# A change to a kernel

A Trainium2 kernel in raw Bass. Each change is traced through the code before it is run; then its result is given, and at the end why.

## The inputs

From the reference program:

~~~python
D_MODEL = 1024
BATCH = 1
SEQ = 512
DEPTH = 1
HG_HEADS = 4
HG_DIM = 128
HG_WIDTH = HG_HEADS * HG_DIM
HG_CHUNK = 64
AT_HEADS = 8
AT_KV_GROUPS = 2
AT_HEAD_DIM = 64
AT_WIDTH = AT_HEADS * AT_HEAD_DIM
AT_KV_WIDTH = AT_KV_GROUPS * AT_HEAD_DIM
Q_LORA = 256
IDX_HEADS = 8
IDX_DIM = 64
TOPK_MAX = 256
Q_BLOCK = 128
REL_BUCKETS = 32
REL_MAX_DIST = 128
D_FF = 4 * D_MODEL
EPS = 1e-6
IN_WIDTHS = (HG_WIDTH, HG_WIDTH, HG_WIDTH, HG_WIDTH,
             Q_LORA, AT_KV_WIDTH, AT_KV_WIDTH,
             IDX_DIM, IDX_HEADS,
             D_MODEL, D_MODEL)
IN_COLS = sum(IN_WIDTHS)
kernel_name = "hybrid_hgrn2_dsa_gated_block"
_drawn_inputs = setup_inputs
def setup_inputs(seed: int = 0) -> dict:
    key = jax.random.key(seed)
    ks = jax.random.split(key, 20)
    f32 = jnp.float32
    def w(k, shape, fan_in):
        return jax.random.normal(k, shape, f32) * (fan_in ** -0.5)
    def gain(k, shape):
        return 1.0 + 0.02 * jax.random.normal(k, shape, f32)
    return {
        "x": jax.random.normal(ks[0], (BATCH, SEQ, D_MODEL), f32),
        "attn_norm_g": gain(ks[1], (DEPTH, D_MODEL)),
        "w_in": w(ks[2], (DEPTH, D_MODEL, IN_COLS), D_MODEL),
        "hgrn_lb_logits": jax.random.normal(ks[3], (DEPTH + 1, HG_WIDTH), f32),
        "hgrn_norm_g": gain(ks[4], (DEPTH, HG_WIDTH)),
        "w_up_hgrn": w(ks[5], (DEPTH, HG_WIDTH, D_MODEL), HG_WIDTH),
        "q_norm_g": gain(ks[6], (DEPTH, Q_LORA)),
        "w_uq": w(ks[7], (DEPTH, Q_LORA, AT_WIDTH), Q_LORA),
        "w_iq": w(ks[8], (DEPTH, Q_LORA, IDX_HEADS * IDX_DIM), Q_LORA),
        "idx_k_norm_g": gain(ks[9], (DEPTH, IDX_DIM)),
        "idx_k_norm_b": 0.02 * jax.random.normal(ks[10], (DEPTH, IDX_DIM), f32),
        "rel_bias": 0.5 * jax.random.normal(ks[11], (REL_BUCKETS, AT_HEADS), f32),
        "w_up_attn": w(ks[12], (DEPTH, AT_WIDTH, D_MODEL), AT_WIDTH),
        "w_o": w(ks[13], (DEPTH, D_MODEL, D_MODEL), D_MODEL),
        "mlp_norm_g": gain(ks[14], (DEPTH, D_MODEL)),
        "w_mlp_in": w(ks[15], (DEPTH, D_MODEL, D_FF), D_MODEL),
        "w_mlp_out": w(ks[16], (DEPTH, D_FF, D_MODEL), D_FF),
        "final_norm_g": gain(ks[17], (D_MODEL,)),
    }
def setup_inputs(seed=0):
    import zlib
    import numpy as np
    out = dict(_drawn_inputs(seed))
    spreads = {}
    factors = {'hgrn_norm_g': 8.0,
     'q_norm_g': 6.429,
     'idx_k_norm_g': 6.682,
     'idx_k_norm_b': 7.197,
     'mlp_norm_g': 3.286,
     'final_norm_g': 2.863}
    for name, (base, spread) in spreads.items():
        noise = np.random.default_rng([zlib.crc32(name.encode()), seed]).standard_normal(out[name].shape)
        drawn = base * np.exp(spread * noise) if base else spread * noise
        out[name] = __import__('jax').numpy.asarray(drawn.astype(out[name].dtype))
    for name, factor in factors.items():
        out[name] = (out[name] * factor).astype(out[name].dtype)
    return out
~~~

## The kernel

This version passes the check below. Parts that the changes do not touch are left out, as marked.

~~~python
from contextlib import ExitStack
import numpy as np
import concourse.bass as bass
from concourse import mybir
F32 = mybir.dt.float32
F32R = mybir.dt.float32r
I32 = mybir.dt.int32
ALU = mybir.AluOpType
ACT = mybir.ActivationFunctionType
AX = mybir.AxisListType
P = 128
T = 512
D = 1024
NT = T // P
KD_ = D // P
# ... lines 16 to 19 left out
AH, DH = 8, 64
GR = 2
QL = 256
IH = 8
TOPK = 128
BUCKETS = 32
F = 4 * D
# ... lines 27 to 30 left out
SLAB = 1024
SLOTS = 4
AHEAD = 3
PLAN = ([("hf", j) for j in range(4)] + [("hq", j) for j in range(4)] + [("c0", j) for j in range(4)]
        + [("c1", 0)] + [("hi", j) for j in range(4)] + [("iq", 0)]
        + [("hg", j) for j in range(4)] + [("uq", 0)] + [("ga", j) for j in range(8)] + [("ua", j) for j in range(4)]
        + [("gb", j) for j in range(8)] + [("ub", j) for j in range(4)] + [("wo", j) for j in range(8)])
NPLAN = len(PLAN)
FB = 512
NFB = F // FB
PER_FB = 8
NSLAB = NPLAN + NFB * PER_FB
AT_SLAB = {k: n for n, k in reversed(list(enumerate(PLAN)))}
K_IDENT, K_MASK, K_RESET, K_CAUSAL = 0, P, P + LEVELS * 64, P + LEVELS * 64 + T
K_FLIP = K_CAUSAL + P
# ... lines 46 to 51 stand in the diff
def build(nc, x, slabs, vecs, consts, onehot, rel_bias, final_g, out):
    with ExitStack() as ctx:
        at = [0]
        base = 16512
        def place(name, off_kb, cols, dt=F32, rows=P):
            return nc.alloc_sbuf_tensor_at(name, [rows, cols], dt, offset=base + int(off_kb * 1024))
        def sem(name):
            return ctx.enter_context(nc.semaphore(name))
        raw = [place(f"raw{s}", 4 * s, SLAB) for s in range(SLOTS)]
        whi = [place(f"whi{s}", 16 + 4 * s, SLAB, F32R) for s in range(SLOTS)]
        wlo = [place(f"wlo{s}", 32 + 4 * s, SLAB, F32R) for s in range(SLOTS)]
        hTh = place("hTh", 48, KD_ * T, F32R)
        hTl = place("hTl", 64, KD_ * T, F32R)
# ... lines 65 to 108 left out
        thb = place("thb", 153, KD_ * T)
        mxh = place("mxh", 88, KD_ * T, F32R)
        mxl = place("mxl", 129, KD_ * T, F32R)
        y = place("y", 153, NT * D)
        ys = place("ys", 113, NT * D)
# ... lines 114 to 120 stand in the diff
        ssq, rsq = small[:, 8:12], small[:, 12:16]
        mv, rik = small[:, 16:24], small[:, 24:28]
        wix = small[:, 28:60]
# ... lines 124 to 134 left out
        ssg, r2y = small[:, 242:246], small[:, 246:250]
        ident = cst[:, K_IDENT:K_IDENT + P]
        reset = cst[:, K_RESET:K_RESET + T]
        causal = cst[:, K_CAUSAL:K_CAUSAL + P]
        flip = cst[:, K_FLIP:K_FLIP + P]
# ... lines 140 to 145 stand in the diff
        const_in, fg_in, y_in, out_done = sem("const_in"), sem("fg_in"), sem("y_in"), sem("out_done")
        ident_in, vec_in = sem("ident_in"), sem("vec_in")
        x_in = [sem(f"x_in{t}") for t in range(NT)]
        names = ("sq_done rs_done xn_done hTh_done cqn_done kd_done stat_done mv_done ikn_done wix_done "
                 "cqh_done acc_done causal_done max_done rep_done am_done lbd_done lbs_done lb_done ghg_done "
# ... lines 151 to 157 stand in the diff
        uses = [0] * 8
        def take(b):
            uses[b] += 1
            return b, uses[b] - 1
        tiles = {}
        for n, (kind, j) in enumerate(PLAN):
            if kind in ("c0", "hi", "hg") and j == 0 or kind == "wo" and j % 4 == 0:
                tiles[n] = [None] * NT
            elif kind in ("c0", "hi", "hg", "wo"):
                tiles[n] = n - 1 if isinstance(tiles[n - 1], list) else tiles[n - 1]
            elif kind == "c1":
                tiles[n] = "side"
            elif kind in ("hf", "hq", "ga", "gb"):
# ... lines 171 to 187 left out
        PRO = 1
        tiles = {n: v if v == "side" else [(b, u + PRO) for b, u in v] for n, v in tiles.items()}
# ... lines 190 to 197 left out
        n_hq, n_hi, n_hg, n_ga, n_ua, n_gb, n_ub, n_wo = (
# ... lines 199 to 221 left out
        L_DIAG = 2
# ... lines 223 to 256 left out
        for n in range(NPLAN):
            if n == n_c1:
                c1_bank = nextb()
            for s in side[n]:
# ... lines 261 to 266 left out
                elif s[0] == "top":
# ... lines 268 to 271 left out
        mlp_bank = [(b, PRO + proj_use[b] if b < 4 else uses[b]) for b in range(8)]
        assert len({PRO + v for v in proj_use}) == 1
        MLP_K = [4, 0, 5, 6, 7, 1, 2, 3]
        MB = PRO + proj_use[0] + 1
        MB2 = [uses[4 + t] + 1 for t in range(NT)]
        by_count, seen = {}, 0
        for n, (kind, j) in enumerate(PLAN):
            if kind in ("c0", "hi", "hg", "wo") and j % 4 != 3:
# ... lines 280 to 303 stand in the diff
        SC_OFF = [0, 128, 384, 768]
        def sc_of(i):
            return sc[:, SC_OFF[i]:SC_OFF[i] + W_of(i)]
# ... lines 307 to 310 left out
        def slab_view(t, s, kt):
            return t[s][:, :].rearrange("p (k c) -> p k c", k=kt)
        hTh3 = hTh[:, :].rearrange("p (k t) -> p k t", k=KD_)
        hTl3 = hTl[:, :].rearrange("p (k t) -> p k t", k=KD_)
        cqh3 = cqh[:, :].rearrange("p (k t) -> p k t", k=2)
        cql3 = cql[:, :].rearrange("p (k t) -> p k t", k=2)
        oah3 = oah[:, :].rearrange("p (k t) -> p k t", k=HG)
        oal3 = oal[:, :].rearrange("p (k t) -> p k t", k=HG)
        obh3 = obh[:, :].rearrange("p (k t) -> p k t", k=4)
# ... lines 320 to 325 stand in the diff
        kd5 = kd[:, :].rearrange("p (t g u d) -> p t g u d", t=NT, g=GR, u=2)
        ikn4 = ikn[:, :].rearrange("p (t u d) -> p t u d", t=NT, u=2)
        iks3 = iks[:, :].rearrange("p (t c) -> p t c", t=NT)
# ... lines 329 to 332 left out
        y3 = y[:, :].rearrange("p (t c) -> p t c", t=NT)
        ys3 = ys[:, :].rearrange("p (t c) -> p t c", t=NT)
        xs3 = xs[:, :].rearrange("p (t c) -> p t c", t=NT)
        tha3 = tha[:, :].rearrange("p (m t) -> p m t", m=KD_)
        thb3 = thb[:, :].rearrange("p (m t) -> p m t", m=KD_)
# ... lines 338 to 350 left out
        @block.sync
        def _(sp):
            sp.dma_start(ident, consts[:, K_IDENT:K_IDENT + P]).then_inc(ident_in, 16)
# ... lines 354 to 366 stand in the diff
            sp.dma_start(oneh[:, :], onehot).then_inc(const_in, 16)
            sp.dma_start(rb[:, :], rel_bias).then_inc(const_in, 16)
            for n in range(SLOTS, NPLAN):
                load(n)
                if n == n_hf + 8:
                    for b, u in BK["bias_rows",]:
                        sp.wait_ge(free[b], u + 1)
# ... lines 374 to 382 stand in the diff
                sp.dma_start(out_t[t][:, c], ys3[:, t, c]).then_inc(out_done, 16)
            sp.wait_ge(out_done, 16 * len(parts_out))
        @block.gpsimd
        def _(pool):
            pg = [0]
            def chain(ins):
                pg[0] += 1
                ins.then_inc(S["pool_step"], 1)
                pool.wait_ge(S["pool_step"], pg[0])
            def rsqrt_mean(dst, src, n, width):
                chain(pool.tensor_scalar(dst, src, 1.0 / width, EPS, ALU.mult, ALU.add))
# ... lines 394 to 399 left out
            def do_side(s):
                if s[0] == "prep":
                    pool.wait_ge(S["sq_done"], SQ_CQ + NT)
                    rsqrt_mean(rsq, ssq, NT, QL).then_inc(S["rq_done"], 1)
                    for g in range(GR):
                        src = c03[:, :, QL + DH * g:QL + DH * g + DH].unsqueeze(2).to_broadcast([P, NT, 2, DH])
                        pool.tensor_copy(kd5[:, :, g], src).then_inc(S["kd_done"], 1)
                    pool.wait_ge(S["mv_done"], NT)
                    mv3 = mv.rearrange("p (t c) -> p t c", c=2)
                    rsqrt_mean(rik, mv3[:, :, 1], NT, 1).then_inc(S["rik_done"], 1)
# ... lines 410 to 420 left out
                if s[0] == "attn" and s[1] < NU:
                    u = s[1]
                    i, h = units[u]
                    if u == 0:
# ... lines 425 to 427 left out
                        pool.wait_ge(full[b], n_ + 1)
# ... lines 429 to 435 left out
                    if far:
                        pool.tensor_scalar(bm[u % 2][:, 0:far], sc_of(i)[:, 0:far], bt3[:, h, 0:1], None, ALU.add)
                    pool.tensor_tensor(bm[u % 2][:, far:w], bt3[:, h, WIN - (w - far):WIN], sc_of(i)[:, far:w],
                                       ALU.add).then_inc(S["bm_done"], 1)
# ... lines 440 to 448 stand in the diff
                chain(pool.tensor_tensor(ssf[:, c], ssf[:, c], ssg[:, c], ALU.add))
# ... lines 450 to 461 stand in the diff
            squares = [0]
            def square(src, width, acc):
# ... lines 464 to 466 left out
                act.activation(junk[:, 0:width], src, ACT.Square, accum_out=acc).then_inc(S["sq_done"], 1)
# ... lines 468 to 470 left out
            hi(0)
            act.wait_ge(vec_in, 16)
            for k in range(KD_):
                act.wait_ge(full[k], 1)
# ... lines 475 to 480 left out
            def copy_out(dst, bu, signal, **kw):
                wait_full(bu)
                act.activation(dst, bank[bu[0]][:, :], kw.pop("func", ACT.Copy), **kw).then_inc(S[signal], 1)
            def evict(n):
# ... lines 485 to 502 left out
                if kind in ("iq", "uq"):
                    dst, w, scale, signal = ((iqs_h, TI, 1.0, "iqh_done") if kind == "iq" else
# ... lines 505 to 543 left out
            def do_side(s):
# ... lines 545 to 604 left out
                if k == "bt":
                    wait_full(BK["out", NT - 1][0])
                    act.wait_ge(S["scr_done"], 16)
                    src = bass.AP(tensor=scratch.tensor, offset=0, ap=[[1, P], [BT_LEN, AH], [1, WIN]])
# ... lines 609 to 620 left out
                if k == "attn":
                    u = s[1]
                    bq, btp, bv = BK[s]
                    if btp is not None:
# ... lines 625 to 629 left out
                        act.activation(et[v % 2][:, 0:W_of(i)], bank[6][:, 0:W_of(i)],
                                       ACT.Copy).then_inc(free[6], 1)
# ... lines 632 to 640 left out
            for n in range(NPLAN):
                hi(n + AHEAD)
# ... lines 643 to 648 left out
            for k in MLP_K:
                copy_out(hTh3[:, k, :], mlp_bank[k], "hTh_done", scale=vec[:, V_MLP + k:V_MLP + k + 1])
            for t in range(NT):
# ... lines 652 to 678 stand in the diff
                dve.wait_ge(full[bu[0]], bu[1] + 1)
            for t in range(NT):
                dve.wait_ge(S["rs_done"], t + 1)
                dve.tensor_scalar(xs3[:, t, :], xs3[:, t, :], rsx[:, t:t + 1], None,
                                  ALU.mult).then_inc(S["xn_done"], 1)
            lo(0)
            dve.wait_ge(vec_in, 16)
            dve.tensor_tensor(lbd, vec[:, V_LB0:V_LB0 + 4], vec[:, V_LB1:V_LB1 + 4],
                              ALU.subtract).then_inc(S["lbd_done"], 1)
            dve.tensor_scalar(ghg, vec[:, V_HG:V_HG + 4], 0.5, None, ALU.mult).then_inc(S["ghg_done"], 1)
            def lo_scaled(dst, bu, scale, hi_ap, hi_sem, val):
                dve.wait_ge(S[hi_sem], val)
                dve.scalar_tensor_tensor(out=dst, in0=bank[bu[0]][:, :], scalar=scale, in1=hi_ap.bitcast(F32),
                                         op0=ALU.mult, op1=ALU.subtract).then_inc(free[bu[0]], 1)
# ... lines 693 to 696 left out
            dve.tensor_scalar(oml, lb, -1.0, 1.0, ALU.mult, ALU.add).then_inc(S["lb_done"], 1)
            lo(2)
            def evict(n):
                kind, j = PLAN[n]
                if kind == "hf":
# ... lines 702 to 705 left out
                    dve.tensor_scalar(f, f, oml[:, j:j + 1], lb[:, j:j + 1], ALU.mult, ALU.add).then_inc(S["f_done"], 1)
# ... lines 707 to 709 left out
                    dst, w, scale, hi_sem = ((iqs_h, TI, 1.0, "iqh_done") if kind == "iq" else
                                             (aqs_h, T, DH ** -0.5, "aqh_done"))
# ... lines 712 to 752 left out
                if kind == "wo" and j % 4 == 3:
                    half = j // 4
                    if half == 0:
                        dve.wait_ge(y_in, 16)
                    for t, (b, u) in enumerate(tiles[n]):
                        wait_full((b, u))
                        yy = y3[:, t, half * 512:(half + 1) * 512]
                        dve.scalar_tensor_tensor(out=yy, in0=bank[b][:, :], scalar=0.5, in1=yy,
                                                 op0=ALU.mult, op1=ALU.add).then_inc(free[b], 1)
            def do_side(s):
# ... lines 763 to 799 left out
                if k == "index":
# ... lines 801 to 804 left out
                    r_ = rel[u % 2][:, 0:W_of(i)]
# ... lines 806 to 811 left out
                if k == "top":
                    _, tiles_, r_ = s
# ... lines 814 to 836 left out
                if k == "diff":
                    l = s[1]
                    B, H = 2 << l, 1 << l
# ... lines 840 to 847 left out
                if k == "mul":
                    l = s[1]
                    B, H = 2 << l, 1 << l
# ... lines 851 to 860 left out
                if k == "put":
                    l = s[1]
                    B, H = 2 << l, 1 << l
# ... lines 864 to 867 left out
                    for q, bu in enumerate(BK["mul", l]):
                        if l:
                            last = BK["diag",] if l == L_DIAG + 1 else BK["mul", l - 1]
# ... lines 871 to 874 left out
                        src = bank[bu[0]][:, :].rearrange("p (u n h) -> p u n h", u=8, h=H)
# ... lines 876 to 926 left out
                if k == "attn":
# ... lines 928 to 938 left out
                    if bv is not None:
# ... lines 940 to 947 left out
                        dve.tensor_scalar(ob3[:, i, h * DH:(h + 1) * DH], bank[7][:, 0:DH], resum[:, v % 2:v % 2 + 1],
                                          None, ALU.mult).then_inc(free[7], 1)
                if k == "obT":
                    for q in range(4):
                        b, u = BK[s][q]
                        dve.wait_ge(S["obh_done"], q + 1)
                        dve.tensor_tensor(obl3[:, q, :], bank[b][:, :], obh3[:, q, :].bitcast(F32),
                                          ALU.subtract).then_inc(free[b], 1)
            for n in range(NPLAN):
                first = [s for s in side[n] if s[0] in ("mul", "put")]
# ... lines 958 to 962 left out
                for s in side[n]:
                    if s not in first:
# ... lines 965 to 967 left out
            for q, k in enumerate(MLP_K):
                lo_scaled(hTl3[:, k, :], mlp_bank[k], vec[:, V_MLP + k:V_MLP + k + 1], hTh3[:, k, :], "hTh_done",
                          KD_ + q + 1)
            def final(t):
                dve.wait_ge(S["rf_done"], t + 1)
# ... lines 973 to 1010 stand in the diff
            def wait_free(bu):
                if bu[1]:
                    pe.wait_ge(free[bu[0]], bu[1])
            def three(dst, lh, ll, rh, rl, start, stop):
                pe.matmul(dst, lh, rh, start=start, stop=False)
                pe.matmul(dst, lh, rl, start=False, stop=False)
                return pe.matmul(dst, ll, rh, start=False, stop=stop)
            def transposes(dst_bu, srcs):
                wait_free(dst_bu)
                for q, src in enumerate(srcs):
                    last = pe.transpose(bank[dst_bu[0]][:, q * P:(q + 1) * P], src, ident)
                last.then_inc(full[dst_bu[0]], 1)
            pe.wait_ge(ident_in, 16)
            for t in range(NT):
                pe.wait_ge(S["xn_done"], t + 1)
                for k in range(KD_):
                    ins = pe.transpose(bank[k][:, t * P:(t + 1) * P], xs3[:, t, k * P:(k + 1) * P], ident)
                    if t == NT - 1:
                        ins.then_inc(full[k], 1)
            def token_slab(n, hi_, lo_, ts, k0, first, last):
                s = n % SLOTS
                wh, wl = slab_view(whi, s, 2), slab_view(wlo, s, 2)
# ... lines 1033 to 1052 left out
            def mms(n):
# ... lines 1054 to 1058 left out
                elif kind == "c1":
                    b, u = c1_bank
                    wait_free(c1_bank)
                    wh = whi[s][:, 0:KD_ * (DH + IH)].rearrange("p (k c) -> p k c", k=KD_)
                    wl = wlo[s][:, 0:KD_ * (DH + IH)].rearrange("p (k c) -> p k c", k=KD_)
# ... lines 1064 to 1087 left out
            def do_side(s):
# ... lines 1089 to 1124 left out
                if k == "mul":
                    l = s[1]
                    B, H = 2 << l, 1 << l
# ... lines 1128 to 1191 left out
                if k == "attn":
# ... lines 1193 to 1213 left out
                    if bv is not None:
# ... lines 1215 to 1224 left out
                        ins.then_inc(full[7], 1)
# ... lines 1226 to 1229 left out
            for n in range(NPLAN):
# ... lines 1231 to 1233 left out
            for k in MLP_K[0:5]:
                wait_free(mlp_bank[k])
            for t in range(NT):
                b, u = tiles[n_wo + 7][t]
                pe.wait_ge(free[b], u + 1)
                for k in MLP_K[0:5]:
                    ins = pe.transpose(bank[k][:, t * P:(t + 1) * P], y3[:, t, k * P:(k + 1) * P], ident)
                    if t == NT - 1:
# ... lines 1242 to 1279 stand in the diff
    k[:, K_IDENT:K_IDENT + P] = np.eye(P)
    for l in range(LEVELS):
        half, width = 1 << l, 2 << l
        t = np.arange(P)
        right = t[t % width >= half]
        same = (p[:, None] // width == right[None, :] // width) & (p[:, None] % width < half)
# ... lines 1286 to 1296 left out
def kernel(x, attn_norm_g, w_in, hgrn_lb_logits, hgrn_norm_g, w_up_hgrn, q_norm_g, w_uq, w_iq, idx_k_norm_g,
# ... lines 1298 to 1300 left out
    A = np.ascontiguousarray
# ... lines 1302 to 1318 left out
        elif kind in by_feature:
# ... lines 1320 to 1322 left out
        elif kind in ("iq", "uq"):
            parts.append(iq if kind == "iq" else uq)
        elif kind in ("ua", "ub"):
# ... lines 1326 to 1331 left out
    slabs = A(np.stack([slab(w) for w in parts]))
# ... lines 1333 to 1335 left out
    two = lambda v: np.concatenate([np.asarray(v)[0]] * 2).reshape(1, P).T
# ... lines 1337 to 1347 left out
~~~

## The check

Each version is built for the chip and then run in the instruction-level simulator with its race detector on. The run must end, and the outputs must be finite and agree with the reference within bounds. A version can fail by a data race, a semaphore race, a deadlock, NaN or inf, wrong values, a read of memory that it has not written, or a refusal by the build. The simulator fills memory that was never written with NaN and refuses most reads of bytes that still belong to an earlier tile.

## Change 1, to the kernel above

~~~diff
--- before.py
+++ after.py
@@ -46,6 +46,7 @@
 K_COLS = K_FLIP + P
 V_ATTN, V_MLP, V_Q, V_HG, V_LB0, V_LB1, V_IKG, V_IKB = 0, 8, 16, 18, 22, 26, 30, 31
 V_COLS = 32
+PRODUCTS = (1, 7, 4, 5, 6, 3, 2)
 WIN = 2 * P
 TI = T - P
 BT_LEN = P + WIN
@@ -114,7 +115,15 @@
         hh = place("hh", 169, 4 * T, F32R)
         hl = place("hl", 177, 4 * T, F32R)
         rt = [place(f"rt{i}", 185 + 2 * i, T) for i in range(2)]
-        hv = [place(f"hv{i}", 189 + 2 * i, T) for i in range(2)]
+        hv = place("hv", 136, 4 * T)
+        br = {"11": place("br11", 88, SLAB), "12": place("br12", 92, SLAB),
+              "21": place("br21", 96, SLAB), "22": place("br22", 100, SLAB)}
+        acc = {p: place(f"acc{p}", 104 + 4 * i, SLAB) for i, p in enumerate((1, 4, 5, 6, 3))}
+        wt1, wt2 = place("wt1", 145, SLAB), place("wt2", 149, SLAB)
+        wt4 = place("wt4", 203.5, SLAB)
+        sa, sb, sx = place("sa", 189, T), place("sb", 191, T), place("sx", 197.5, T)
+        ah = [place(f"ah{i}", 169 + 2 * i if i < 4 else 116 + 2 * i, T, F32R) for i in range(7)]
+        al = [place(f"al{i}", 177 + 2 * i if i < 4 else 122 + 2 * i, T, F32R) for i in range(7)]
         fg = place("fg", 193, D)
         junk = place("junk", 203.5, 1024)
         ssx, rsx = small[:, 0:4], small[:, 4:8]
@@ -140,6 +149,7 @@
         bank = [ctx.enter_context(nc.psum_tensor(f"bank{b}", [P, 512], F32)) for b in range(8)]
         scratch = nc.dram_tensor("bias_rows", [AH, BT_LEN], F32).ap()
         raw_in = [sem(f"raw_in{s}") for s in range(SLOTS)]
+        br_in = {k: sem(f"br_in{k}") for k in br}
         hi_done, lo_done, slab_used = sem("hi_done"), sem("lo_done"), sem("slab_used")
         full = [sem(f"full{b}") for b in range(8)]
         free = [sem(f"free{b}") for b in range(8)]
@@ -151,7 +161,8 @@
                  "f_done k_done ln_done scan_done th_done diff_done ex_done xm_done a_zero d0_done d1_done "
                  "e1_done qd_done kk_done ro_done on_done oah_done scr_done bt_in bm_done e_done "
                  "rsum_done obh_done mix_done mxh_done mxl_done hv_done hh_done hl_done fin_done rq_done "
-                 "rik_done ry_done rf_done pool_step iqh_done aqh_done kdh_done ikh_done ikl_done")
+                 "rik_done ry_done rf_done pool_step acc_zero wt_done s_done ah_done al_done mix1_done mix2_done "
+                 "mix3_done mix4_done mix5_done iqh_done aqh_done kdh_done ikh_done ikl_done")
         S = {n: sem(n) for n in names.split()}
         SQ_X, SQ_CQ, SQ_HG, SQ_Y, SQ_F = 0, NT, 2 * NT, 2 * NT + 4 * HG, 3 * NT + 4 * HG
         side = {n: [] for n in range(NPLAN)}
@@ -280,24 +291,28 @@
                 seen += 1
                 by_count[n] = seen
         BY_COUNT = seen
-        def used_up(n, it=None):
-            if it is not None:
-                m = n - NPLAN
-                if m in (4, 6):
-                    return slab_used, it * 2 + (BY_COUNT + m // 2 - 1)
-                if m == 5:
-                    return full[7], it + (MB2[3] + 1)
-                if m in (-1, 7):
-                    return full[3], it * 2 + (MB if m == -1 else MB + 2)
-                return full[m], it * 2 + (MB + 1)
+        def used_up(n):
             if n in by_count:
                 return slab_used, by_count[n]
             b, u = c1_bank if tiles[n] == "side" else tiles[n][-1]
             return full[b], u + 1
-        def loop_blocks(eng, body):
-            with eng.Fori(0, NFB - 1, 1) as it:
-                body(it, False)
-            body(NFB - 1, True)
+        NST = NFB - 1
+        WPB = 4 + len(PRODUCTS)
+        PBANKS = ((0, 1), (4, 5), (2, 3), (0, 1), (2, 3), (0, 1), (6, 7))
+        KEPT = (1, 6)
+        USE_B = [4, 4, 3, 3]
+        def in_use(m, it):
+            return it * USE_B[m] + MB
+        def out_use(p, q, it):
+            b = PBANKS[p][q]
+            return it * USE_B[b] + (MB + {0: 1, 3: 2, 5: 3, 2: 1, 4: 2}[p])
+        def product_full(p, q, it):
+            b = PBANKS[p][q]
+            return full[b], it + (MB2[b - 4] + 1) if p in KEPT else out_use(p, q, it) + 1
+        def loop_blocks(eng, body, last):
+            with eng.Fori(0, NST, 1) as it:
+                body(it)
+            last(NST)
         OUT_PARTS = [[slice(0, D)]] * (NT - 1) + [[slice(0, D // 2), slice(D // 2, D)]]
         def W_of(i):
             return (i + 1) * P
@@ -320,6 +335,15 @@
         obl3 = obl[:, :].rearrange("p (k t) -> p k t", k=4)
         mxh3 = mxh[:, :].rearrange("p (k t) -> p k t", k=KD_)
         mxl3 = mxl[:, :].rearrange("p (k t) -> p k t", k=KD_)
+        hv3 = hv[:, :].rearrange("p (k t) -> p k t", k=4)
+        def a_part(r, c):
+            return hv3[:, 2 * c:2 * c + 2, 256 * r:256 * r + 256]
+        def two(t):
+            return t[:, :].rearrange("p (k t) -> p k t", k=2)
+        a_src = [a_part(0, 0), two(sa), a_part(1, 1), two(sb), two(sx), two(sa), a_part(0, 1)]
+        w_src = [br["11"], br["12"], wt4, wt1, wt2, br["22"], br["21"]]
+        w_last = [br["11"], br["21"], br["12"], br["22"]]
+        w_last_in = ["11", "21", "12", "22"]
         hh3 = hh[:, :].rearrange("p (k t) -> p k t", k=4)
         hl3 = hl[:, :].rearrange("p (k t) -> p k t", k=4)
         c03 = c0s[:, :].rearrange("p (t c) -> p t c", t=NT)
@@ -354,13 +378,17 @@
             for t in range(NT):
                 sp.dma_start(xs3[:, t, :], x_t[t]).then_inc(x_in[t], 16)
             sp.dma_start(vec[:, :], vecs).then_inc(vec_in, 16)
-            def load(n, dyn=None):
+            def load(n):
                 s = n % SLOTS
                 if n >= SLOTS:
-                    sp.wait_ge(lo_done, n - SLOTS + 1 if dyn is None else dyn * PER_FB + (n - SLOTS + 1))
-                sp.dma_start(raw[s][:, :], slabs[n] if dyn is None else
-                             slabs[bass.ds(dyn * PER_FB + n, 1), :, :].rearrange("a p c -> (a p) c")
-                             ).then_inc(raw_in[s], 16)
+                    sp.wait_ge(lo_done, n - SLOTS + 1)
+                sp.dma_start(raw[s][:, :], slabs[n]).then_inc(raw_in[s], 16)
+            def mlp_slab(m, it):
+                return slabs[bass.ds(it * PER_FB + (NPLAN + m), 1), :, :].rearrange("a p c -> (a p) c")
+            def load_out(it):
+                for k, m, after in (("11", 4, WPB - 3), ("12", 6, WPB - 5), ("22", 7, WPB - 1), ("21", 5, WPB)):
+                    sp.wait_ge(lo_done, it * WPB + (NPLAN - WPB + after))
+                    sp.dma_start(br[k][:, :], mlp_slab(m, it)).then_inc(br_in[k], 16)
             for n in range(SLOTS):
                 load(n)
             sp.dma_start(cst[:, P:K_COLS], consts[:, P:K_COLS]).then_inc(const_in, 16)
@@ -374,9 +402,17 @@
                     sp.dma_start(scratch, rbias[:, :]).then_inc(S["scr_done"], 16)
             sp.wait_ge(S["mxl_done"], KD_)
             sp.dma_start(fg[:, :], final_g.partition_broadcast(P)).then_inc(fg_in, 16)
-            with sp.Fori(0, NFB, 1) as it:
-                for m in range(PER_FB):
-                    load(NPLAN + m, it)
+            for m in range(4):
+                load(NPLAN + m)
+            b, u = tiles[n_wo + 7][-1]
+            sp.wait_ge(full[b], u + 1)
+            with sp.Fori(0, NST, 1) as it:
+                load_out(it)
+                for m in range(4):
+                    sp.wait_ge(lo_done, it * WPB + (NPLAN + m + 1))
+                    sp.dma_start(raw[(NPLAN + m) % SLOTS][:, :], mlp_slab(m, it + 1)
+                                 ).then_inc(raw_in[(NPLAN + m) % SLOTS], 16)
+            load_out(NST)
             parts_out = [(t, c) for t in range(NT) for c in OUT_PARTS[t]]
             for q, (t, c) in enumerate(parts_out):
                 sp.wait_ge(S["fin_done"], q + 1)
@@ -440,9 +476,52 @@
             for n in range(NPLAN):
                 for s in side[n]:
                     do_side(s)
+            b, u = tiles[n_ub + 3][-1]
+            pool.wait_ge(full[b], u + 1)
+            for p in acc:
+                pool.memset(acc[p][:, :], 0.0).then_inc(S["acc_zero"], 1)
             pool.wait_ge(S["sq_done"], SQ_Y + NT)
             chain(rsqrt_mean(rsy, ssy, NT, D))
             pool.tensor_tensor(r2y, rsy, rsy, ALU.mult).then_inc(S["ry_done"], 1)
+            def block_(it):
+                def arrived(k):
+                    pool.wait_ge(br_in[k], it * 16 + 16)
+                def stepped(signal, val):
+                    pool.wait_ge(S[signal], it * 4 + val)
+                arrived("11")
+                arrived("12")
+                pool.tensor_tensor(wt1[:, :], br["12"][:, :], br["11"][:, :], ALU.subtract).then_inc(S["wt_done"], 1)
+                arrived("22")
+                stepped("wt_done", 1)
+                pool.tensor_tensor(br["12"][:, :], br["22"][:, :], br["12"][:, :], ALU.subtract).then_inc(S["wt_done"], 1)
+                stepped("hv_done", 2)
+                pool.tensor_tensor(two(sa), a_part(0, 0), a_part(1, 0), ALU.subtract).then_inc(S["s_done"], 1)
+                stepped("wt_done", 2)
+                pool.tensor_tensor(wt2[:, :], br["22"][:, :], wt1[:, :], ALU.subtract).then_inc(S["wt_done"], 1)
+                arrived("21")
+                stepped("wt_done", 3)
+                pool.tensor_tensor(wt4[:, :], wt2[:, :], br["21"][:, :], ALU.subtract).then_inc(S["wt_done"], 1)
+                stepped("hv_done", 4)
+                pool.tensor_tensor(two(sb), a_part(1, 0), a_part(1, 1), ALU.add).then_inc(S["s_done"], 1)
+                stepped("s_done", 2)
+                pool.tensor_tensor(two(sx), two(sb), a_part(0, 0), ALU.subtract).then_inc(S["s_done"], 1)
+                stepped("s_done", 3)
+                pool.wait_ge(S["al_done"], it * 7 + 2)
+                pool.tensor_tensor(two(sa), a_part(0, 1), two(sx), ALU.subtract).then_inc(S["s_done"], 1)
+            def last_(it):
+                for q in range(2):
+                    pool.wait_ge(free[q], out_use(5, q, NST - 1) + 1)
+                    pool.wait_ge(free[2 + q], out_use(4, q, NST - 1) + 1)
+                pool.tensor_tensor(acc[6][:, :], acc[6][:, :], acc[1][:, :], ALU.add).then_inc(S["mix1_done"], 1)
+                pool.tensor_tensor(acc[3][:, :], acc[3][:, :], acc[5][:, :], ALU.add).then_inc(S["mix2_done"], 1)
+                pool.wait_ge(S["mix1_done"], 1)
+                pool.wait_ge(S["mix2_done"], 1)
+                pool.tensor_tensor(acc[3][:, :], acc[3][:, :], acc[6][:, :], ALU.add).then_inc(S["mix3_done"], 1)
+                for q in range(2):
+                    pool.wait_ge(free[4 + q], MB2[q] + 1)
+                pool.tensor_tensor(acc[4][:, :], wt1[:, :], acc[4][:, :], ALU.subtract).then_inc(S["mix4_done"], 1)
+                pool.tensor_tensor(acc[5][:, :], wt1[:, :], acc[5][:, :], ALU.add).then_inc(S["mix5_done"], 1)
+            loop_blocks(pool, block_, last_)
             for t in range(NT):
                 pool.wait_ge(S["sq_done"], SQ_F + NT + t + 1)
                 c = slice(t, t + 1)
@@ -450,12 +529,11 @@
                 rsqrt_mean(rsf[:, c], ssf[:, c], 1, D).then_inc(S["rf_done"], 1)
         @block.scalar
         def _(act):
-            def hi(n, it=None):
+            def hi(n):
                 s = n % SLOTS
-                arrived = 16 * (n // SLOTS + 1)
-                act.wait_ge(raw_in[s], arrived if it is None else it * (16 * PER_FB // SLOTS) + arrived)
+                act.wait_ge(raw_in[s], 16 * (n // SLOTS + 1))
                 if n >= SLOTS:
-                    act.wait_ge(*used_up(n - SLOTS, it))
+                    act.wait_ge(*used_up(n - SLOTS))
                 act.copy(whi[s][:, :], raw[s][:, :]).then_inc(hi_done, 1)
             def wait_full(bu):
                 act.wait_ge(full[bu[0]], bu[1] + 1)
@@ -652,27 +730,82 @@
                 b, u = tiles[n_wo + 7][t]
                 act.wait_ge(free[b], u + 1)
                 square(y3[:, t, :], D, ssy[:, t:t + 1])
-            def block_(it, last):
-                for m in range(PER_FB):
-                    if not (last and m + AHEAD >= PER_FB):
-                        hi(NPLAN + m + AHEAD, it)
-                    if m < 4:
-                        act.wait_ge(full[m], it * 2 + (MB + 1))
-                        act.activation(rt[m % 2][:, :], bank[m][:, :], ACT.Relu).then_inc(free[m], 1)
-                        act.wait_ge(S["hv_done"], it * 4 + (m + 1))
-                        act.activation(hh3[:, m, :], hv[m % 2][:, :], ACT.Copy).then_inc(S["hh_done"], 1)
-            loop_blocks(act, block_)
+            def hi_in(m, it):
+                s = (NPLAN + m) % SLOTS
+                act.wait_ge(raw_in[s], it * 16 + 16 * ((NPLAN + m) // SLOTS + 1))
+                act.copy(whi[s][:, :], raw[s][:, :]).then_inc(hi_done, 1)
+            def hi_out(k, it):
+                s = (NPLAN + 4 + k) % SLOTS
+                act.copy(whi[s][:, :], w_src[k][:, :]).then_inc(hi_done, 1)
+            def relu(m, it):
+                act.wait_ge(full[m], in_use(m, it) + 1)
+                if m >= 2:
+                    act.wait_ge(S["hv_done"], it * 4 + (m - 1))
+                act.activation(rt[m % 2][:, :], bank[m][:, :], ACT.Relu).then_inc(free[m], 1)
+            def a_hi(k, it, signal, val):
+                act.wait_ge(S[signal], it * 4 + val)
+                act.activation(two(ah[k]), a_src[k], ACT.Copy).then_inc(S["ah_done"], 1)
+            def block_(it):
+                act.wait_ge(full[7], it + MB2[3])
+                hi_in(3, it)
+                relu(0, it)
+                act.wait_ge(br_in["11"], it * 16 + 16)
+                hi_out(0, it)
+                relu(1, it)
+                act.wait_ge(S["wt_done"], it * 4 + 2)
+                hi_out(1, it)
+                a_hi(0, it, "hv_done", 2)
+                relu(2, it)
+                act.wait_ge(S["wt_done"], it * 4 + 4)
+                hi_out(2, it)
+                a_hi(1, it, "s_done", 1)
+                relu(3, it)
+                hi_out(3, it)
+                a_hi(2, it, "hv_done", 4)
+                act.wait_ge(*product_full(0, 1, it))
+                hi_out(4, it)
+                a_hi(3, it, "s_done", 2)
+                act.wait_ge(*product_full(1, 1, it))
+                hi_out(5, it)
+                a_hi(4, it, "s_done", 3)
+                act.wait_ge(*product_full(2, 1, it))
+                hi_out(6, it)
+                a_hi(5, it, "s_done", 4)
+                a_hi(6, it, "hv_done", 4)
+                act.wait_ge(*product_full(4, 1, it))
+                hi_in(0, it + 1)
+                act.wait_ge(*product_full(5, 1, it))
+                hi_in(1, it + 1)
+                act.wait_ge(*product_full(6, 1, it))
+                hi_in(2, it + 1)
+            def last_(it):
+                for m in range(4):
+                    if m == 0:
+                        hi_in(3, it)
+                    else:
+                        act.wait_ge(full[m - 1], in_use(m - 1, it) + 1)
+                        k = m - 1
+                        act.wait_ge(br_in[w_last_in[k]], it * 16 + 16)
+                        s = (NPLAN + 4 + k) % SLOTS
+                        act.copy(whi[s][:, :], w_last[k][:, :]).then_inc(hi_done, 1)
+                    relu(m, it)
+                    act.wait_ge(S["hv_done"], it * 4 + (m + 1))
+                    act.activation(hh3[:, m, :], hv3[:, m, :], ACT.Copy).then_inc(S["hh_done"], 1)
+                act.wait_ge(br_in[w_last_in[3]], it * 16 + 16)
+                s = (NPLAN + 7) % SLOTS
+                act.copy(whi[s][:, :], w_last[3][:, :]).then_inc(hi_done, 1)
+            loop_blocks(act, block_, last_)
             for t in range(NT):
-                act.wait_ge(free[4 + t], MB2[t] + NFB)
+                act.wait_ge(free[4 + t], MB2[t] + 2)
                 square(y3[:, t, 0:512], 512, ssf[:, t:t + 1])
             for t in range(NT):
-                act.wait_ge(free[t], MB + 2 * NFB)
+                act.wait_ge(free[t], in_use(t, NST) + 2)
                 square(y3[:, t, 512:D], 512, ssg[:, t:t + 1])
         @block.vector
         def _(dve):
-            def lo(n, it=None):
+            def lo(n):
                 s = n % SLOTS
-                dve.wait_ge(hi_done, n + 1 if it is None else it * PER_FB + (n + 1))
+                dve.wait_ge(hi_done, n + 1)
                 dve.tensor_tensor(wlo[s][:, :], raw[s][:, :], whi[s][:, :].bitcast(F32),
                                   ALU.subtract).then_inc(lo_done, 1)
             def wait_full(bu):
@@ -973,38 +1106,108 @@
                 for c in OUT_PARTS[t]:
                     dve.scalar_tensor_tensor(out=ys3[:, t, c], in0=y3[:, t, c], scalar=rsf[:, t:t + 1], in1=fg[:, c],
                                              op0=ALU.mult, op1=ALU.mult).then_inc(S["fin_done"], 1)
-            def block_(it, last):
-                for m in range(PER_FB):
-                    if not (last and m + AHEAD >= PER_FB):
-                        lo(NPLAN + m + AHEAD, it)
-                    if m < 4:
-                        dve.wait_ge(free[m], it * 2 + (MB + 1))
-                        if m:
-                            dve.wait_ge(S["hl_done"], it * 4 + m)
-                        dve.tensor_tensor(hv[m % 2][:, :], rt[m % 2][:, :], rt[m % 2][:, :],
-                                          ALU.mult).then_inc(S["hv_done"], 1)
-                        dve.wait_ge(S["hh_done"], it * 4 + (m + 1))
-                        dve.tensor_tensor(hl3[:, m, :], hv[m % 2][:, :], hh3[:, m, :].bitcast(F32),
-                                          ALU.subtract).then_inc(S["hl_done"], 1)
-                    if m in (5, 7):
-                        half = (m - 5) // 2
+            def lo_op(q, src, it):
+                s = (NPLAN + q) % SLOTS
+                dve.wait_ge(hi_done, it * WPB + (NPLAN + q + 1))
+                dve.tensor_tensor(wlo[s][:, :], src[:, :], whi[s][:, :].bitcast(F32), ALU.subtract).then_inc(lo_done, 1)
+            def lo_in(m, it):
+                lo_op(m, raw[(NPLAN + m) % SLOTS], it)
+            def lo_out(k, it):
+                lo_op(4 + k, w_src[k], it)
+            def square_relu(m, it):
+                dve.wait_ge(free[m], in_use(m, it) + 1)
+                r_ = rt[m % 2][:, :]
+                dve.tensor_tensor(hv3[:, m, :], r_, r_, ALU.mult).then_inc(S["hv_done"], 1)
+            def a_lo(k, it):
+                dve.wait_ge(S["ah_done"], it * 7 + (k + 1))
+                dve.tensor_tensor(two(al[k]), a_src[k], two(ah[k]).bitcast(F32), ALU.subtract).then_inc(S["al_done"], 1)
+            def gather(p, it):
+                for q in range(2):
+                    b = PBANKS[p][q]
+                    dve.wait_ge(*product_full(p, q, it))
+                    a_ = acc[PRODUCTS[p]][:, q * T:(q + 1) * T]
+                    dve.tensor_tensor(a_, bank[b][:, :], a_, ALU.add).then_inc(free[b], 1)
+            def block_(it):
+                lo_in(3, it)
+                square_relu(0, it)
+                lo_out(0, it)
+                square_relu(1, it)
+                lo_out(1, it)
+                a_lo(0, it)
+                square_relu(2, it)
+                lo_out(2, it)
+                a_lo(1, it)
+                square_relu(3, it)
+                lo_out(3, it)
+                a_lo(2, it)
+                gather(0, it)
+                a_lo(3, it)
+                lo_out(4, it)
+                a_lo(4, it)
+                lo_out(5, it)
+                gather(2, it)
+                a_lo(5, it)
+                a_lo(6, it)
+                lo_out(6, it)
+                gather(3, it)
+                gather(4, it)
+                lo_in(0, it + 1)
+                gather(5, it)
+                lo_in(1, it + 1)
+                lo_in(2, it + 1)
+            def add_y(t, half, src):
+                yy = y3[:, t, half * 512:(half + 1) * 512]
+                return dve.scalar_tensor_tensor(out=yy, in0=src, scalar=r2y[:, t:t + 1], in1=yy, op0=ALU.mult, op1=ALU.add)
+            def last_(it):
+                def w_lo(k):
+                    lo_op(4 + k, w_last[k], it)
+                def h_lo(m):
+                    dve.wait_ge(S["hh_done"], m + 1)
+                    dve.tensor_tensor(hl3[:, m, :], hv3[:, m, :], hh3[:, m, :].bitcast(F32),
+                                      ALU.subtract).then_inc(S["hl_done"], 1)
+                lo_in(3, it)
+                dve.wait_ge(S["ry_done"], 1)
+                for q in range(2):
+                    dve.wait_ge(*product_full(6, q, NST - 1))
+                    add_y(q, 0, bank[6 + q][:, :]).then_inc(free[6 + q], 1)
+                    add_y(q, 0, acc[1][:, q * T:(q + 1) * T])
+                dve.wait_ge(S["mix1_done"], 1)
+                for q in range(2):
+                    dve.wait_ge(*product_full(1, q, NST - 1))
+                    dve.tensor_tensor(wt1[:, q * T:(q + 1) * T], bank[4 + q][:, :], acc[6][:, q * T:(q + 1) * T],
+                                      ALU.add).then_inc(free[4 + q], 1)
+                square_relu(0, it)
+                h_lo(0)
+                w_lo(0)
+                square_relu(1, it)
+                h_lo(1)
+                w_lo(1)
+                dve.wait_ge(S["mix3_done"], 1)
+                for q in range(2):
+                    add_y(q, 1, acc[3][:, q * T:(q + 1) * T])
+                square_relu(2, it)
+                h_lo(2)
+                w_lo(2)
+                for signal, half, p in (("mix4_done", 0, 4), ("mix5_done", 1, 5)):
+                    dve.wait_ge(S[signal], 1)
+                    for q in range(2):
+                        add_y(2 + q, half, acc[p][:, q * T:(q + 1) * T])
+                square_relu(3, it)
+                h_lo(3)
+                w_lo(3)
+                for half in range(2):
+                    for t in range(NT):
                         if half == 0:
-                            dve.wait_ge(S["hl_done"], it * 4 + 4)
-                        for t in range(NT):
-                            if half == 0:
-                                b = 4 + t
-                                dve.wait_ge(full[b], it + (MB2[t] + 1))
-                            else:
-                                b = t
-                                dve.wait_ge(full[b], it * 2 + (MB + 2))
-                            yy = y3[:, t, half * 512:(half + 1) * 512]
-                            dve.scalar_tensor_tensor(out=yy, in0=bank[b][:, :], scalar=r2y[:, t:t + 1], in1=yy,
-                                                     op0=ALU.mult, op1=ALU.add).then_inc(free[b], 1)
-                            if last and half == 1 and t:
-                                final(t - 1)
-            dve.wait_ge(S["ry_done"], 1)
+                            b = 4 + t
+                            dve.wait_ge(full[b], MB2[t] + NST + 1)
+                        else:
+                            b = t
+                            dve.wait_ge(full[b], in_use(t, it) + 2)
+                        add_y(t, half, bank[b][:, :]).then_inc(free[b], 1)
+                        if half == 1 and t:
+                            final(t - 1)
             dve.wait_ge(fg_in, 16)
-            loop_blocks(dve, block_)
+            loop_blocks(dve, block_, last_)
             final(NT - 1)
         @block.tensor
         def _(pe):
@@ -1242,38 +1445,62 @@
                         ins.then_inc(full[k], 1)
             for k in MLP_K[5:8]:
                 transposes(mlp_bank[k], [y3[:, t, k * P:(k + 1) * P] for t in range(NT)])
-            def block_(it, last):
-                for m in range(PER_FB):
-                    n = NPLAN + m
-                    s = n % SLOTS
-                    pe.wait_ge(lo_done, it * PER_FB + (n + 1))
-                    if m < 4:
-                        wh, wl = slab_view(whi, s, KD_), slab_view(wlo, s, KD_)
-                        pe.wait_ge(free[m], it * 2 + MB)
-                        for q, k in enumerate(MLP_K):
-                            if m == 0:
-                                pe.wait_ge(free[k], mlp_bank[k][1] + 1)
-                            ins = three(bank[m][:, :], wh[:, k, :], wl[:, k, :], hTh3[:, k, :], hTl3[:, k, :],
-                                        q == 0, q == KD_ - 1)
-                        ins.then_inc(full[m], 1)
-                    else:
-                        wh, wl = slab_view(whi, s, 2), slab_view(wlo, s, 2)
-                        first, k0 = m % 2 == 0, 2 * (m % 2)
-                        for t in range(NT):
-                            for kk in range(2):
-                                k = k0 + kk
-                                if m < 6 and t == 0:
-                                    pe.wait_ge(S["hl_done"], it * 4 + (k + 1))
-                                b = 4 + t if m < 6 else t
-                                if first and kk == 0:
-                                    pe.wait_ge(free[b], it + MB2[t] if m < 6 else it * 2 + (MB + 1))
-                                ins = three(bank[b][:, :], hh3[:, k, t * P:(t + 1) * P], hl3[:, k, t * P:(t + 1) * P],
-                                            wh[:, kk, :], wl[:, kk, :], first and kk == 0, k == 3)
-                                if k == 3:
-                                    ins.then_inc(full[b], 1)
-                        if first:
-                            ins.then_inc(slab_used, 1)
-            loop_blocks(pe, block_)
+            def hidden(m, it):
+                s = (NPLAN + m) % SLOTS
+                wh, wl = slab_view(whi, s, KD_), slab_view(wlo, s, KD_)
+                pe.wait_ge(lo_done, it * WPB + (NPLAN + m + 1))
+                pe.wait_ge(free[m], in_use(m, it))
+                for q, k in enumerate(MLP_K):
+                    if m == 0:
+                        pe.wait_ge(free[k], mlp_bank[k][1] + 1)
+                    ins = three(bank[m][:, :], wh[:, k, :], wl[:, k, :], hTh3[:, k, :], hTl3[:, k, :],
+                                q == 0, q == KD_ - 1)
+                ins.then_inc(full[m], 1)
+            def block_(it, begin=False, end=False):
+                for m in range(4):
+                    hidden(m, it)
+                for p in range(len(PRODUCTS)):
+                    s = (NPLAN + 4 + p) % SLOTS
+                    wh, wl = slab_view(whi, s, 2), slab_view(wlo, s, 2)
+                    kept = p in KEPT
+                    pe.wait_ge(lo_done, it * WPB + (NPLAN + 4 + p + 1))
+                    pe.wait_ge(S["al_done"], it * 7 + (p + 1))
+                    for q in range(2):
+                        b = PBANKS[p][q]
+                        if not kept:
+                            pe.wait_ge(free[b], out_use(p, q, it))
+                        elif begin:
+                            pe.wait_ge(free[b], MB2[b - 4])
+                        for kk in range(2):
+                            ins = three(bank[b][:, :], two(ah[p])[:, kk, q * P:(q + 1) * P],
+                                        two(al[p])[:, kk, q * P:(q + 1) * P], wh[:, kk, :], wl[:, kk, :],
+                                        (begin or not kept) and kk == 0, (end or not kept) and kk == 1)
+                        ins.then_inc(full[b], 1)
+            def last_(it):
+                for m in range(4):
+                    hidden(m, it)
+                for m in range(4, PER_FB):
+                    s = (NPLAN + m) % SLOTS
+                    wh, wl = slab_view(whi, s, 2), slab_view(wlo, s, 2)
+                    first, k0 = m % 2 == 0, 2 * (m % 2)
+                    pe.wait_ge(lo_done, it * WPB + (NPLAN + m + 1))
+                    for t in range(NT):
+                        b = 4 + t if m < 6 else t
+                        for kk in range(2):
+                            k = k0 + kk
+                            if m < 6 and t == 0:
+                                pe.wait_ge(S["hl_done"], k + 1)
+                            if first and kk == 0:
+                                pe.wait_ge(free[b], MB2[t] + 1 if m < 6 else in_use(t, it) + 1)
+                            ins = three(bank[b][:, :], hh3[:, k, t * P:(t + 1) * P], hl3[:, k, t * P:(t + 1) * P],
+                                        wh[:, kk, :], wl[:, kk, :], first and kk == 0, k == 3)
+                            if k == 3:
+                                ins.then_inc(full[b], 1)
+            block_(0, begin=True)
+            with pe.Fori(1, NST - 1, 1) as it:
+                block_(it)
+            block_(NST - 1, end=True)
+            last_(NST)
 def constants():
     p = np.arange(P)
     k = np.zeros((P, K_COLS), np.float32)
~~~

### Trace

1. Hunks in order.
 - `PRODUCTS` adds seven product numbers.
 - Placement: `hv` becomes one tile at 136 KB; `br`, `acc`, `wt1`, `wt2`, `wt4`, `sa`, `sb`, `sx`, `ah`, `al` are new.
 - Semaphores: `br_in`, `acc_zero`, `wt_done`, `s_done`, `ah_done`, `al_done` and `mix1_done` to `mix5_done`.
 - Counting: `in_use`, `out_use`, `product_full`, `WPB` = 11, `NST` = 7.
 - Views: `a_part`, `a_src`, `w_src`, `w_last`.
 - SP: `load_out` and a new loop. Pool: zeroing of `acc`, operand sums, final mixing.
 - ACT: `hi_in`, `hi_out`, `a_hi`, `last_`. DVE: `lo_op`, `gather`, `add_y`, `last_`. PE: seven products on eight banks, plus an ordinary last block.

2. Is the algebra right? `a_part(r, c)` takes token half r and feature half c. Old slab 4 is features 0-1, output half 0 (B11); 5 is B21; 6 is B12; 7 is B22, and `load_out` agrees. T1 = B12-B11, T3 = B22-B12 in place, T2 = B22-T1, T4 = T2-B21. S3 = A11-A21, S1 = A21+A22, S2 = S1-A11, S4 = A12-S2. The pairs are A11·B11, S3·T3, A22·T4, S1·T1, S2·T2, S4·B22, A12·B21, matching 1, 7, 4, 5, 6, 3, 2. Mixing gives C11 = P1+P2, C12 = P1+P6+P5+P3, C21 = P1+P6+P7-P4, C22 = P1+P6+P7+P5. Values agree with the reference if every access is ordered.

3. Do the weight slots line up? `NPLAN` = 55, so m = 0..10 use slots 3,0,1,2,3,0,1,2,3,0,1, and block it+1 begins in slot 3 again; 55+11 = 66 and 66 % 4 = 2 would be expected for m = 0. The code, however, uses `(NPLAN + m) % SLOTS` without it, so slot 3 is fixed for m = 0 by construction. Its previous user is m = 8 (p = 4), and `product_full(4, 1, it)` precedes `hi_in(0, it + 1)`. Slot 0 follows p = 5, slot 1 follows p = 6, slot 2 (previous p = 3) follows `act.wait_ge(full[7], it + MB2[3])`. Inside the block, slots 3,0,1,2 follow `relu(0..3)`, then p = 0,1,2. Each is covered.

4. Raw loads: slot 3 has 14 loads by n = 55, and `16 * (55 // 4 + 1)` = 224. Each block adds 16. For it = 6 the loop loads block 7. SP waits `it * WPB + 56 + m`, the lo of the same m, before overwriting. Good.

5. `load_out` reuse: "11" waits for lo m = 7, past `wt1` and `lo_out(0)`; "12" for m = 5; "22" for m = 9; "21" for m = 10. Those lo operations follow the Pool reads through `wt_done` and `hi_done`. In block 7 `br_in` reaches 128 = 7*16+16. `br` lies on `mxh` (88-104); SP first waits for the last wo matmul. Closed.

6. PSUM counts. Banks 0, 1 serve hidden, p 0, 3, 5: four uses. Banks 2, 3 serve hidden, p 2, 4: three. At it = 0 `out_use` is MB+1, MB+2, MB+3; at it = 3 bank 0 starts at MB+12; at it = 7 hidden waits for MB+28. The `free` increments are one relu plus three gathers, so they agree. Banks 4 to 7 accumulate over seven blocks, `start` only with `begin`, and no other start touches those banks, so no `has_written` bits are cleared midway, as the PSUM page of the Trainium skill requires. `full` reaches MB2+7, then MB2+8 in the last block, matching `MB2[t] + NST + 1`.

7. Does anything deadlock? DVE gathers 0 before p = 3 needs bank 0, gathers 2 before p = 4, gathers 3 before p = 5. Pool's S4 waits for `al_done` 2, produced before DVE's `a_lo(5)`. `hi_in(2, it + 1)` waits for p = 6, whose `lo_out(6)` precedes DVE's `lo_in(2, it + 1)`. In `last_`, `mix1` needs only past gathers; `mix4` needs `free[4 + q]` of MB2+1, given by the `wt1` adds earlier on DVE. No cycle.

8. `acc_zero` has no waiter: who orders the memsets before `gather(0)`? DVE passes `a_lo(1)`, behind `ah_done` 2, behind `s_done` 1, which Pool issues after the memsets and several chained waits. Each Pool core goes through its instructions in turn, and completion needs all cores, so the zeros have landed. Whether other tenants of 104-124 KB are finished at that moment rests on lines left out; no guess is made.

9. Aliases: `sa` is rewritten after `al_done` 2, and its next-block write follows `hv_done`. `wt4` shares 203.5 with `junk`; Pool waits for `SQ_Y + NT` first. `ah` and `al` on `hh` and `hl` are read by PE before the last block's relu. `ys` (113-129) overlaps `acc` and `ah`; `final` runs after those reads. `sx` at 197.5 has neighbours not printed.

10. DVE's own ordering over `acc`: gather in block it+1 reads what DVE wrote in block it. Its wait on `product_full` leads through PE's `free[b]` wait to the earlier gather. Ordered with no direct self-wait.

11. Now `y` in `last_`:
 `add_y(q, 0, bank[6 + q][:, :]).then_inc(free[6 + q], 1)`
 `add_y(q, 0, acc[1][:, q * T:(q + 1) * T])`
 Both have `out=yy, ... in1=yy` over the same 512 columns. For q = 0 the first writes `y3[:, 0, 0:512]`, and the next DVE instruction reads and rewrites it. Is there a wait? None stands between; `free[6]` is incremented, yet DVE never waits for it here. Could another engine carry the order? The next wait is `product_full(6, 1, ...)`, after the second add. The VectorE page states that DRAIN does not make a same-engine read-after-write safe without a semaphore; the measured tail of a tile came back stale. Here the accumulate chain is exactly back to back, once for each q. The changed file itself treats self-order as real: the old loop had DVE wait on its own `hl_done`, and Pool waits on its own `wt_done` and `mix1_done`.

12. Other `add_y` pairs: `y3[:, q, 1]` and `y3[:, 2+q]` are touched again only after `full` waits, behind PE, behind `hl_done` from later DVE work. Those are ordered. Only the pair in step 11 lacks an edge.

13. Weighing: slots, banks, counts and algebra close. The unordered read-after-write on `y3[:, q, 0:512]` is present on every run, so a data race is the likely first failure. The remaining doubt is whether the detector orders adjacent instructions of one engine; should it do so, the version would pass.

Verdict before the run: it fails with a data race (chance of passing: 36 in 100).

### Result

The version failed with a data race.

~~~text
RaceCondition: Single-core race (core 0)
READ(y_116) without proper synchronization with prior op WRITE(y_116) which is DVE instruction #740, but this READ is only synchronized with DVE instructions through #731.
Prior Instruction I-2773 : DVE TensorScalarPtr wait:S[full6]>=59 out=[dt.float32@y_116_set:[[4096, 128], [1, 512]]] in=[dt.float32@bank6_set:[[512, 128], [1, 512]], dt.float32@small_65_set+246:[[256, 128], [1, 1]], dt.float32@y_116_set:[[4096, 128], [1, 512]]] op0=AluOpType.mult reverse0=False op1=AluOpType.add reverse1=False apply_transpose=False is_tensor_scalar_addr=False is_scalar_tensor_tensor=True is_tensor_tensor_scan=False negate_second_output=False  update:S[free6]++1
Current Instruction I-2774 : DVE TensorScalarPtr out=[dt.float32@y_116_set:[[4096, 128], [1, 512]]] in=[dt.float32@acc1_127_set:[[1024, 128], [1, 512]], dt.float32@small_65_set+246:[[256, 128], [1, 1]], dt.float32@y_116_set:[[4096, 128], [1, 512]]] op0=AluOpType.mult reverse0=False op1=AluOpType.add reverse1=False apply_transpose=False is_tensor_scalar_addr=False is_scalar_tensor_tensor=True is_tensor_tensor_scan=False negate_second_output=False 
~~~

## Trying a fix

Step 11 names this fault. Prior I-2773 (#740) writes y and raises free[6]; current I-2774 reads y, synchronized only through #731. The q = 1 pair repeats it with free[7]. Each second add_y needs its predecessor's completion, already signalled at MB2[2 + q] + 1.

~~~diff
--- before.py
+++ after.py
@@ -1171,4 +1171,5 @@
                     dve.wait_ge(*product_full(6, q, NST - 1))
                     add_y(q, 0, bank[6 + q][:, :]).then_inc(free[6 + q], 1)
+                    dve.wait_ge(free[6 + q], MB2[2 + q] + 1)
                     add_y(q, 0, acc[1][:, q * T:(q + 1) * T])
                 dve.wait_ge(S["mix1_done"], 1)
~~~

The wait closes both pairs. The count is right: PE starts the kept product at MB2[b - 4], the seven blocks add nothing to free[6] or free[7], and the first add brings one. PE's last block already waits for that value. No increment is added, so other counts stand, and the wait depends only on an instruction already issued. The remaining risk is a fault in the last block or its final sums that this message hid; the printed waits there appear to close. Chance of passing: 84 in 100.

The patched version passed the check.

The check stopped on the q = 0 pair; the q = 1 pair has the same form by the code, and the one added line mends both, so the run does not test it alone. With the waits, every later access passes too, though the patched version was not run on a chip. The patch cures the fault, since each second add now starts after the first one's completion. It gives up only the overlap within each pair. No part of the change is taken back, and no further place to mend shows.

## Why change 1 failed

The VectorE page of the Trainium skill gives the rule: issue order on DVE, DRAIN included, does not make a same-engine read-after-write safe; a semaphore wait does. Before the change, each block made one addition to a given half of `y3`, and the next waited on `full[b]`, which led back through PE to the earlier add.

Harm on a chip is unclear (not run): the page measured stale scalars and a stale tail read by the next instruction, but here the second add starts at column 0 and reaches the tail after 480 earlier columns.

The trace in hindsight. The verdict before the run was right. Step 11 decided it: it named the back-to-back `add_y` pair, the missing wait on `free[6]`, and the rule. Recounted, steps 4 to 6 hold: slot 3 with 14 loads (224), `br_in` 128 in block 7, MB+28, and MB2+8. In step 6, one relu plus three gathers is the count for banks 0 and 1; banks 2 and 3 get one relu plus two gathers, for their three uses. Step 13's doubt, whether the detector orders neighbouring instructions of one engine, is settled for these two DVE instructions: it does not. Step 8 left the earlier tenants of 104 to 124 KB to omitted lines, and step 9 left the neighbours of `sx` open; the patched version keeps both placements and passes. It also adds no wait to the other `add_y` pairs, so its pass bears out step 12: their order through `full`, PE and later DVE work suffices for the check.

To carry over. When a change splits an in-place update into two consecutive DVE instructions over the same columns of a tile, check that a wait or an explicit drain before the second covers the first one's completion, the wait either on a semaphore that the first or a later DVE compute instruction increments, or through another engine that has waited on one; an increment that nobody waits on orders nothing.
